# Second feed-forward phase: the ScalarE and VectorE convolution and gating of a finished up tile is scheduled one weight block later

A Trainium2 kernel in raw Bass, reviewed for correctness before it was run.

## The reference

~~~python
import jax, jax.numpy as jnp
from jax import lax
import numpy as np
D_MODEL = 2048
BATCH = 1
SEQ = 256
DEPTH = 1
CHUNK = 64
HG_HEADS = 8
HG_DK = 128
HG_DV = 128
HG_WIDTH = HG_HEADS * HG_DV
AT_HEADS = 16
AT_DH = 64
AT_WIDTH = AT_HEADS * AT_DH
LEFT_CHUNKS = 8
BAND = (LEFT_CHUNKS + 1) * CHUNK
REL_CLIP = 256
N_REL = 2 * REL_CLIP + 1
D_FF = 4 * D_MODEL
N_BRANCH = 2
EPS = 1e-6
D_IN = 4 * HG_WIDTH + 3 * AT_WIDTH + N_BRANCH * D_MODEL
SPLIT_POINTS = (HG_WIDTH, 2 * HG_WIDTH, 3 * HG_WIDTH, 4 * HG_WIDTH,
                4 * HG_WIDTH + AT_WIDTH, 4 * HG_WIDTH + 2 * AT_WIDTH, 4 * HG_WIDTH + 3 * AT_WIDTH)
def rms_norm(x, w):
    xf = x.astype(jnp.float32)
    y = xf * lax.rsqrt(jnp.mean(xf * xf, axis=-1, keepdims=True) + EPS)
    return (y * w.astype(jnp.float32)).astype(x.dtype)
def hgrn2_scan(q, k, v, log_g):
    B, H, T, DK = q.shape
    DV = v.shape[-1]
    nc = T // CHUNK
    def to_chunks(a):
        return a.reshape(B, H, nc, CHUNK, a.shape[-1]).transpose(2, 0, 1, 3, 4)
    causal = jnp.tril(jnp.ones((CHUNK, CHUNK), dtype=bool))
    def step(S, inp):
        qc, kc, vc, gc = inp
        b = jnp.cumsum(gc, axis=2)
        o_inter = jnp.einsum('bhtk,bhkv->bhtv', qc * jnp.exp(b), S)
        diff = b[:, :, :, None, :] - b[:, :, None, :, :]
        decay = jnp.exp(jnp.where(causal[:, :, None], diff, -jnp.inf))
        scores = jnp.einsum('bhtk,bhtsk,bhsk->bhts', qc, decay, kc)
        o_intra = jnp.einsum('bhts,bhsv->bhtv', scores, vc)
        b_last = b[:, :, -1:, :]
        S_new = jnp.exp(b_last[:, :, 0, :])[..., None] * S + jnp.einsum(
            'bhsk,bhsv->bhkv', kc * jnp.exp(b_last - b), vc)
        return S_new, o_inter + o_intra
    S0 = jnp.zeros((B, H, DK, DV), jnp.float32)
    _, o = lax.scan(step, S0, (to_chunks(q), to_chunks(k), to_chunks(v), to_chunks(log_g)))
    return o.transpose(1, 2, 0, 3, 4).reshape(B, H, T, DV)
def chunk_band_attention(q, k, v, rel_bias):
    B, H, T, Dh = q.shape
    nc = T // CHUNK
    pad = LEFT_CHUNKS * CHUNK
    kp = jnp.pad(k, ((0, 0), (0, 0), (pad, 0), (0, 0)))
    vp = jnp.pad(v, ((0, 0), (0, 0), (pad, 0), (0, 0)))
    idx = (jnp.arange(nc) * CHUNK)[:, None] + jnp.arange(BAND)[None, :]
    kb = kp[:, :, idx, :]
    vb = vp[:, :, idx, :]
    qc = q.reshape(B, H, nc, CHUNK, Dh)
    valid = idx >= pad
    t = jnp.arange(CHUNK)
    j = jnp.arange(BAND)
    rel = t[:, None] + pad - j[None, :]
    rel_idx = jnp.clip(rel, -REL_CLIP, REL_CLIP) + REL_CLIP
    bias = rel_bias[:, rel_idx].astype(jnp.float32)
    s = jnp.einsum('bhnqd,bhnkd->bhnqk', qc, kb).astype(jnp.float32) * (Dh ** -0.5) + bias[:, None]
    s = jnp.where(valid[:, None, :], s, -jnp.inf)
    p = jax.nn.softmax(s, axis=-1).astype(v.dtype)
    o = jnp.einsum('bhnqk,bhnkd->bhnqd', p, vb)
    return o.reshape(B, H, T, Dh)
def mixer_block(u, w_in, lb, hg_norm_w, rel_bias, w_branch_a, w_branch_b, w_out):
    B, T, _ = u.shape
    z = u @ w_in
    hq, hf, hi, hg, aq, ak, av, gates = jnp.split(z, SPLIT_POINTS, axis=-1)
    def to_heads(a, h):
        return a.reshape(B, T, h, -1).transpose(0, 2, 1, 3)
    f = jax.nn.sigmoid(hf.astype(jnp.float32))
    g = lb + (1.0 - lb) * f
    log_g = jnp.log(g)
    kk = 1.0 - g
    q = jax.nn.silu(hq.astype(jnp.float32)) * (HG_DK ** -0.5)
    o = hgrn2_scan(to_heads(q, HG_HEADS), to_heads(kk, HG_HEADS),
                   to_heads(hi.astype(jnp.float32), HG_HEADS), to_heads(log_g, HG_HEADS))
    o = o.transpose(0, 2, 1, 3)
    o = rms_norm(o, hg_norm_w) * jax.nn.silu(hg.reshape(B, T, HG_HEADS, HG_DV).astype(jnp.float32))
    y_a = o.reshape(B, T, HG_WIDTH).astype(u.dtype)
    ya = chunk_band_attention(to_heads(aq, AT_HEADS), to_heads(ak, AT_HEADS),
                              to_heads(av, AT_HEADS), rel_bias)
    y_b = ya.transpose(0, 2, 1, 3).reshape(B, T, AT_WIDTH)
    gate_a, gate_b = jnp.split(jax.nn.sigmoid(gates), 2, axis=-1)
    merged = gate_a * (y_a @ w_branch_a) + gate_b * (y_b @ w_branch_b)
    return merged @ w_out
def first_inputs(seed: int = 0) -> dict:
    key = jax.random.key(seed)
    ks = jax.random.split(key, 13)
    f32 = jnp.float32
    x = jax.random.normal(ks[0], (BATCH, SEQ, D_MODEL), f32)
    w_in = jax.random.normal(ks[1], (DEPTH, D_MODEL, D_IN), f32) * D_MODEL ** -0.5
    lb_logits = jax.random.normal(ks[2], (DEPTH + 1, HG_WIDTH), f32)
    hg_norm_w = 1.0 + 0.02 * jax.random.normal(ks[3], (DEPTH, HG_DV), f32)
    rel_bias = 0.1 * jax.random.normal(ks[4], (DEPTH, AT_HEADS, N_REL), f32)
    w_branch_a = jax.random.normal(ks[5], (DEPTH, HG_WIDTH, D_MODEL), f32) * HG_WIDTH ** -0.5
    w_branch_b = jax.random.normal(ks[6], (DEPTH, AT_WIDTH, D_MODEL), f32) * AT_WIDTH ** -0.5
    w_out = jax.random.normal(ks[7], (DEPTH, D_MODEL, D_MODEL), f32) * D_MODEL ** -0.5
    norm_mix_w = 1.0 + 0.02 * jax.random.normal(ks[8], (DEPTH, D_MODEL), f32)
    norm_mlp_w = 1.0 + 0.02 * jax.random.normal(ks[9], (DEPTH, D_MODEL), f32)
    w_up = jax.random.normal(ks[10], (DEPTH, D_MODEL, D_FF), f32) * D_MODEL ** -0.5
    w_down = jax.random.normal(ks[11], (DEPTH, D_FF, D_MODEL), f32) * D_FF ** -0.5
    norm_final_w = 1.0 + 0.02 * jax.random.normal(ks[12], (D_MODEL,), f32)
    return {"x": x, "w_in": w_in, "lb_logits": lb_logits, "hg_norm_w": hg_norm_w,
            "rel_bias": rel_bias, "w_branch_a": w_branch_a, "w_branch_b": w_branch_b,
            "w_out": w_out, "norm_mix_w": norm_mix_w, "norm_mlp_w": norm_mlp_w,
            "w_up": w_up, "w_down": w_down, "norm_final_w": norm_final_w}
def first_block(x, w_in, lb_logits, hg_norm_w, rel_bias, w_branch_a, w_branch_b, w_out,
              norm_mix_w, norm_mlp_w, w_up, w_down, norm_final_w):
    lb_all = jnp.cumsum(jax.nn.softmax(lb_logits.astype(jnp.float32), axis=0), axis=0)
    h = x
    for l in range(DEPTH):
        h = h + mixer_block(rms_norm(h, norm_mix_w[l]), w_in[l], lb_all[l], hg_norm_w[l],
                            rel_bias[l], w_branch_a[l], w_branch_b[l], w_out[l])
        u = rms_norm(h, norm_mlp_w[l])
        h = h + jnp.square(jax.nn.relu(u @ w_up[l])) @ w_down[l]
    return rms_norm(h, norm_final_w)
GRID_W = 64
GM_GROUPS = 8
GM_HEAD = 128
GM_WIDTH = GM_GROUPS * GM_HEAD
CHUNK_2 = 128
NA_HEADS = 16
NA_HEAD_DIM = 64
NA_WIDTH = NA_HEADS * NA_HEAD_DIM
NA_KR = 8
NA_KC = 16
IN_COLS = 2 * GM_WIDTH + 3 * NA_WIDTH + N_BRANCH * D_MODEL
D_FF_2 = 5504
CONV_W = 3
RMS_EPS = 1e-6
LN_EPS = 1e-5
NEG_INF = -1e30
def rms_norm_2(x, g):
    xf = x.astype(jnp.float32)
    y = xf * lax.rsqrt(jnp.mean(xf * xf, axis=-1, keepdims=True) + RMS_EPS)
    return (y * g.astype(jnp.float32)).astype(x.dtype)
def gmlp_branch(uv, ln_g, ln_b, w_s, b_s):
    b, t, _ = uv.shape
    uv = jax.nn.gelu(uv)
    u, v = jnp.split(uv, 2, axis=-1)
    vf = v.astype(jnp.float32)
    mu = jnp.mean(vf, axis=-1, keepdims=True)
    var = jnp.mean(jnp.square(vf - mu), axis=-1, keepdims=True)
    v = ((vf - mu) * lax.rsqrt(var + LN_EPS) * ln_g.astype(jnp.float32)
         + ln_b.astype(jnp.float32)).astype(u.dtype)
    v = v.reshape(b, t // CHUNK_2, CHUNK_2, GM_GROUPS, GM_HEAD)
    mixed = jnp.einsum('gpq,bnqgc->bnpgc', w_s, v) + b_s.T[None, None, :, :, None]
    return u * mixed.reshape(b, t, GM_WIDTH)
def neighbourhood_attn(q, k, v, rpb):
    b, t, _ = q.shape
    rows = t // GRID_W
    kr = min(NA_KR, rows)
    def to_grid(z):
        return z.reshape(b, rows, GRID_W, NA_HEADS, NA_HEAD_DIM).transpose(0, 3, 1, 2, 4)
    qg, kg, vg = to_grid(q), to_grid(k), to_grid(v)
    r = jnp.arange(rows)
    row_start = jnp.clip(r - kr // 2, 0, rows - kr)
    row_idx = row_start[:, None] + jnp.arange(kr)[None, :]
    k_blk = kg[:, :, row_idx]
    v_blk = vg[:, :, row_idx]
    c = jnp.arange(GRID_W)
    col_start = jnp.clip(c - NA_KC // 2, 0, GRID_W - NA_KC)
    in_win = (c[None, :] >= col_start[:, None]) & (c[None, :] < col_start[:, None] + NA_KC)
    dr_i = (row_idx - r[:, None]) + (NA_KR - 1)
    dc_i = jnp.clip(c[None, :] - c[:, None], -(NA_KC - 1), NA_KC - 1) + (NA_KC - 1)
    bias = rpb.astype(jnp.float32)[:, dr_i[:, None, :, None], dc_i[None, :, None, :]]
    bias = jnp.where(in_win[None, None, :, None, :], bias, NEG_INF)
    scale = NA_HEAD_DIM ** -0.5
    s = jnp.einsum('bhrcd,bhrikd->bhrcik', qg.astype(jnp.float32),
                   k_blk.astype(jnp.float32)) * scale + bias[None]
    p = jax.nn.softmax(s.reshape(b, NA_HEADS, rows, GRID_W, kr * GRID_W), axis=-1)
    p = p.reshape(b, NA_HEADS, rows, GRID_W, kr, GRID_W)
    o = jnp.einsum('bhrcik,bhrikd->bhrcd', p, v_blk.astype(jnp.float32))
    return o.transpose(0, 2, 3, 1, 4).reshape(b, t, NA_WIDTH).astype(q.dtype)
def mixer_block_2(x, g_norm, w_in, ln_g, ln_b, w_s, b_s, rpb, w_branch, w_out):
    h = rms_norm_2(x, g_norm)
    proj = h @ w_in
    uv, qkv, gates = jnp.split(proj, [2 * GM_WIDTH, 2 * GM_WIDTH + 3 * NA_WIDTH], axis=-1)
    q, k, v = jnp.split(qkv, 3, axis=-1)
    y_a = gmlp_branch(uv, ln_g, ln_b, w_s, b_s)
    y_b = neighbourhood_attn(q, k, v, rpb)
    g_a, g_b = jnp.split(jax.nn.sigmoid(gates), 2, axis=-1)
    merged = g_a * (y_a @ w_branch[:GM_WIDTH]) + g_b * (y_b @ w_branch[GM_WIDTH:])
    return x + merged @ w_out
def conv_ffn(x, g_norm, w_up, conv_k, conv_b, w_down):
    h = rms_norm_2(x, g_norm)
    up = h @ w_up
    t = up.shape[1]
    pad = jnp.pad(up, ((0, 0), (1, 1), (0, 0)))
    up = (pad[:, :t] * conv_k[0] + pad[:, 1:t + 1] * conv_k[1]
          + pad[:, 2:t + 2] * conv_k[2] + conv_b)
    gate, val = jnp.split(up, 2, axis=-1)
    return x + (jax.nn.silu(gate) * val) @ w_down
def second_inputs(seed: int = 0) -> dict:
    key = jax.random.key(seed)
    ks = jax.random.split(key, 17)
    f32 = jnp.float32
    n = lambda k, s: jax.random.normal(k, s, f32)
    return {
        "x": n(ks[0], (BATCH, SEQ, D_MODEL)),
        "norm_mix": 1.0 + 0.1 * n(ks[1], (DEPTH, D_MODEL)),
        "w_in": n(ks[2], (DEPTH, D_MODEL, IN_COLS)) * D_MODEL ** -0.5,
        "gm_ln_g": 1.0 + 0.1 * n(ks[3], (DEPTH, GM_WIDTH)),
        "gm_ln_b": 0.01 * n(ks[4], (DEPTH, GM_WIDTH)),
        "gm_w_s": n(ks[5], (DEPTH, GM_GROUPS, CHUNK_2, CHUNK_2)) * CHUNK_2 ** -0.5,
        "gm_b_s": 1.0 + 0.1 * n(ks[6], (DEPTH, GM_GROUPS, CHUNK_2)),
        "na_rpb": 0.5 * n(ks[7], (DEPTH, NA_HEADS, 2 * NA_KR - 1, 2 * NA_KC - 1)),
        "w_branch": n(ks[8], (DEPTH, GM_WIDTH + NA_WIDTH, D_MODEL)) * GM_WIDTH ** -0.5,
        "w_out": n(ks[9], (DEPTH, D_MODEL, D_MODEL)) * D_MODEL ** -0.5,
        "norm_ffn": 1.0 + 0.1 * n(ks[10], (DEPTH, D_MODEL)),
        "w_up": n(ks[11], (DEPTH, D_MODEL, 2 * D_FF_2)) * D_MODEL ** -0.5,
        "conv_k": n(ks[12], (DEPTH, CONV_W, 2 * D_FF_2)) * CONV_W ** -0.5,
        "conv_b": 0.01 * n(ks[13], (DEPTH, 2 * D_FF_2)),
        "w_down": n(ks[14], (DEPTH, D_FF_2, D_MODEL)) * D_FF_2 ** -0.5,
        "norm_final": 1.0 + 0.1 * n(ks[15], (D_MODEL,)),
    }
def second_block(x, norm_mix, w_in, gm_ln_g, gm_ln_b, gm_w_s, gm_b_s, na_rpb, w_branch, w_out,
              norm_ffn, w_up, conv_k, conv_b, w_down, norm_final):
    for l in range(DEPTH):
        x = mixer_block_2(x, norm_mix[l], w_in[l], gm_ln_g[l], gm_ln_b[l], gm_w_s[l], gm_b_s[l],
                        na_rpb[l], w_branch[l], w_out[l])
        x = conv_ffn(x, norm_ffn[l], w_up[l], conv_k[l], conv_b[l], w_down[l])
    return rms_norm_2(x, norm_final)
def setup_inputs(seed=0):
    out = dict(first_inputs(seed))
    for name, value in second_inputs(seed + 1).items():
        if name != "x":
            out[name + "_2"] = value
    return out
def reference(
    x, w_in, lb_logits, hg_norm_w, rel_bias, w_branch_a, w_branch_b, w_out, norm_mix_w,
    norm_mlp_w, w_up, w_down, norm_final_w, norm_mix_2, w_in_2, gm_ln_g_2, gm_ln_b_2, gm_w_s_2,
    gm_b_s_2, na_rpb_2, w_branch_2, w_out_2, norm_ffn_2, w_up_2, conv_k_2, conv_b_2, w_down_2,
    norm_final_2,
):
    x = first_block(
        x, w_in, lb_logits, hg_norm_w, rel_bias, w_branch_a, w_branch_b, w_out, norm_mix_w,
        norm_mlp_w, w_up, w_down, norm_final_w,
    )
    return second_block(
        x, norm_mix_2, w_in_2, gm_ln_g_2, gm_ln_b_2, gm_w_s_2, gm_b_s_2, na_rpb_2, w_branch_2,
        w_out_2, norm_ffn_2, w_up_2, conv_k_2, conv_b_2, w_down_2, norm_final_2,
    )
_drawn_inputs = setup_inputs
def setup_inputs(seed=0):
    import zlib
    import numpy as np
    out = dict(_drawn_inputs(seed))
    spreads = {}
    factors = {'hg_norm_w': 6.794,
     'rel_bias': 5.947,
     'norm_mix_w': 4.459,
     'gm_ln_b_2': 8.0,
     'conv_b_2': 8.0,
     'norm_mlp_w': 8.0}
    for name, (base, spread) in spreads.items():
        noise = np.random.default_rng([zlib.crc32(name.encode()), seed]).standard_normal(out[name].shape)
        drawn = base * np.exp(spread * noise) if base else spread * noise
        out[name] = __import__('jax').numpy.asarray(drawn.astype(out[name].dtype))
    for name, factor in factors.items():
        out[name] = (out[name] * factor).astype(out[name].dtype)
    return out
~~~

## The kernel before

This version passed the check below.

Parts that the change does not touch are left out, as marked.

~~~python
from contextlib import ExitStack
import concourse.bass as bass
import numpy as np
from concourse import mybir
F32 = mybir.dt.float32
F32R = mybir.dt.float32r
BF16 = mybir.dt.bfloat16
ALU = mybir.AluOpType
ACT = mybir.ActivationFunctionType
AX_X = mybir.AxisListType.X
ds = bass.ds
P = 128
T = 256
NT = T // P
D = 2048
KD = D // P
HEADS = 8
WIDTH = HEADS * P
FF1 = 4 * D // P
FF2 = 5504 // P
N_REL = 513
RPB_R, RPB_C = 15, 31
AT_SCALE = 64 ** -0.5
HG_SCALE = P ** -0.5
MASKED = -3.0e38
RMS_EPS = 1e-6
LN_EPS = 1e-5
NREL_COLS = 384
RPB_BACK = RPB_R * RPB_C - 1 - (10 * RPB_C + 63 + 15)
SLOTS = 5
REUSE = 4
LEAD = 4
KB = 8
BLOCK = KB * P
# ... lines 35 to 64 left out
class Step:
    def __init__(self, kind, group, t, value=0, half=0):
        self.kind, self.group, self.t, self.value, self.half = kind, group, t, value, half
def up_steps(group, t, values):
# ... lines 69 to 84 left out
FFN = ffn_steps()
# ... lines 86 to 89 left out
def phases():
    tail = {b: (FF2 % KB, 2 * P) for b, s in enumerate(FFN["ffn2first"]) if s.kind == "down"}
    plan = [("heads1", HEADS, 22, 11, 11, None), ("branch1", 2, 16, 16, 16, None), ("out1", 2, 16, 8, 0, None),
# ... lines 93 to 97 left out
            ("ffn2first", 1, *ffn_counts("ffn2first"), tail),
            ("ffn2", FF2 // KB // 2, *ffn_counts("ffn2"), None),
            ("ffn2last", 1, *ffn_counts("ffn2last"), None)]
    out, before = {}, None
# ... lines 102 to 104 left out
class Link:
    def __init__(self, eng, sem):
        self.eng, self.sem, self.base, self.k, self.i, self.per = eng, sem, 0, 0, None, 0
    def __call__(self, ins):
        self.k += 1
        ins.then_inc(self.sem, 1)
        at = self.base + self.k
        self.eng.wait_ge(self.sem, at if self.i is None else self.i * self.per + at)
    def enter(self, i, per):
        self.base, self.k, self.i, self.per = self.base + self.k, 0, i, per
# ... lines 115 to 122 left out
):
    ph = phases()
    last_phase = ph["ffn2last"]
    with ExitStack() as ctx:
        def sb(name, shape, dt=F32):
            return ctx.enter_context(nc.sbuf_tensor(name, shape, dt))
        def psum(name):
            return ctx.enter_context(nc.psum_tensor(name, [P, 512], F32))
        def sem(name):
            return ctx.enter_context(nc.semaphore(name))
# ... lines 133 to 136 left out
        XU = sb("XU", [P, KD, 2 * T], F32R)
        XY = sb("XY", [P, KD, 2 * T], F32R)
        G = sb("G", [P, 2 * KD, T])
# ... lines 140 to 142 left out
        ident = sb("ident", [P, P])
        ones = sb("ones", [P, P])
        cols = sb("cols", [P, P])
        convc = sb("convc", [P, 4, 2 * FF2])
        small = sb("small", [P, 64])
        HS = sb("HS", [P, 4, 4, P])
        work = sb("work", [P, 9, T + 2])
        cross = sb("cross", [P, 2, T])
        rs = sb("rs", [P, T])
        rs1 = sb("rs1", [P, T])
        sqacc = sb("sqacc", [P, 2, T])
        sqb = sb("sqb", [P, 2, T])
        lg_hi = sb("lg_hi", [P, NT, P], F32R)
        lg_lo = sb("lg_lo", [P, NT, P], F32R)
        AT = sb("AT", [P, 3, P])
        kTop = sb("kTop", [P, P])
        v_nat = sb("v_nat", [P, NT, P])
        av_nat = sb("av_nat", [P, NT, P])
        probs = sb("probs", [P, NT, 2, T])
        pT = sb("pT", [P, 4, P])
        bias = sb("bias", [P, 2, NREL_COLS])
        soft = sb("soft", [P, 4, 2, 2])
        acc = [psum("acc0"), psum("acc1")]
        acc_first = psum("acc_first")
        psE, psA, psT, psS, psX = (psum(n) for n in ("psE", "psA", "psT", "psS", "psX"))
        rpb_back = nc.dram_tensor("rpb_back", (2 * HEADS, RPB_R * RPB_C), F32, kind="Internal").ap()
        C_MIX1, C_MLP1, C_FIN1, C_MIX2, C_FFN2, C_FIN2, C_LB, C_LNG, C_LNB = 0, 16, 32, 48, 64, 80, 96, 112, 120
        eps_rms, eps_ln, hgw = small[:, 0:1], small[:, 1:2], small[:, 2:3]
        lbc, omlb, fm2 = small[:, 8:16], small[:, 16:24], small[:, 24:40]
        lbt = small[:, 40:64]
        def wk(n):
            return work[:, n, 0:T]
        four_banks = [acc[0], acc[1], psT, psX]
        def ffn_bank(name, t):
            shift = -ffn_counts(name)[1] % 4 if name.endswith("first") else 0
            return four_banks[(t + shift) % 4]
        def gate_of(i, b):
            j, half = divmod(b, 2)
            return i * 16 + (4 * (j // 2) + 2 * half + j % 2)
        def mixed_before(b, blocks):
            return [b // 2 - 1] if b and b % 2 == 0 else [b // 2] if b == blocks - 1 else []
        def made(name, i, group):
            if group < 0:
                return 0
            return (i * 2 + group) * KB + (0 if name.startswith("ffn1") else FF2 % KB)
        def ring_half(group, n):
            return group % 2 * KB + n
        landed = [sem(f"landed{s}") for s in range(SLOTS)]
        hi_done, lo_dve, lo_pool, w_used = sem("hi_done"), sem("lo_dve"), sem("lo_pool"), sem("w_used")
        acc_free, cross_ready = sem("acc_free"), sem("cross_ready")
        dve_step, act_step = sem("dve_step"), sem("act_step")
        x_in, c_in, v_in = sem("x_in"), sem("c_in"), sem("v_in")
        h_ready, sq_ready, sq_added, uh_ready, x_ready = (
            sem(n) for n in ("h_ready", "sq_ready", "sq_added", "uh_ready", "x_ready"))
        sq2_ready, sq2_added = sem("sq2_ready"), sem("sq2_added")
        stat_done, rs_ready = sem("stat_done"), sem("rs_ready")
        names = {}
        def S(name):
            if name not in names:
                names[name] = sem(name)
            return names[name]
        CREDIT = REUSE
        TILE_CREDIT = 2
        block = ctx.enter_context(nc.Block())
        def weight_source(name, i, b):
            def part(w, row, ntiles, col, ncols=P):
                n = w.shape[1]
                return w.tensor, row * n + col, [[n, P], [P * n, ntiles], [1, ncols]]
            half = b % 2
            if name == "heads1":
                t = b // 2
                starts = [0, 1, 3, 2, 5, 4, 6]
                col = starts[t] * WIDTH + i * P if t < 7 else (7 * WIDTH + (t - 7) // 2 * D + (t - 7) % 2 * P + i * (2 * P))
                return part(w_in[0], half * BLOCK, KB, col)
            if name == "heads2":
                t = b // 2
                starts = [0, 3, 2, 4]
                col = starts[t] * WIDTH + i * P if t < 4 else (5 * WIDTH + (t - 4) // 2 * D + (t - 4) % 2 * P + i * (2 * P))
                return part(w_in_2[0], half * BLOCK, KB, col)
            if name == "gmv":
                return part(w_in_2[0], half * BLOCK, KB, WIDTH + b // 2 * P)
            if name == "branch1":
                return part((w_branch_a, w_branch_b)[half][0], 0, KB, i * (8 * P) + b // 2 * P)
            if name == "branch2":
                return part(w_branch_2[0], half * BLOCK, KB, i * (8 * P) + b // 2 * P)
            if name in ("out1", "out2"):
                return part((w_out if name == "out1" else w_out_2)[0], half * BLOCK, KB, i * (8 * P) + b // 2 * P)
            step = FFN[name][b]
            if name.startswith("ffn1"):
                first = (i * 2 + step.group) * BLOCK
                if step.kind == "up":
                    return part(w_up[0], step.half * BLOCK, KB, first + step.t * P)
                return part(w_down[0], first, KB, step.t * P)
            first = 0 if step.group < 0 else (FF2 % KB) * P + (i * 2 + step.group) * BLOCK
            if step.kind == "up":
                return part(w_up_2[0], step.half * BLOCK, KB, first + (step.t + step.value * FF2) * P)
            if step.group < 0:
                return part(w_down_2[0], 0, FF2 % KB, step.t * P, 2 * P)
            return part(w_down_2[0], first, KB, step.t * P)
        @block.sync
        def _(sp):
# ... lines 244 to 255 left out
            def side(name, i, b):
                if name == "heads1" and b == 6:
                    offset = sp.snap(i * (2 * N_REL) + 1)
                    sp.wait_ge(S("scores_read1"), i * 2)
# ... lines 260 to 291 left out
        def _(pe):
# ... lines 293 to 308 left out
            def bank_free(p, i, t):
                pe.wait_ge(acc_free, p.tile(i, t) - 1 + TILE_CREDIT)
# ... lines 311 to 446 left out
            def branches(name):
                p = ph[name]
                X = XY if name == "branch1" else XU
                x = name[-1]
                with pe.Fori(0, p.iters) as i:
                    for b in range(p.blocks):
                        pe.wait_ge(acc_free, p.tile(i, b) - 3 + TILE_CREDIT)
# ... lines 454 to 459 left out
            def out_projection(name):
                p = ph[name]
                X = XU if name == "out1" else XY
# ... lines 463 to 470 left out
            def ffn_bank_free(p, i, t):
                back = 1 if p.name.endswith("first") and t < 4 else 3
                pe.wait_ge(acc_free, p.tile(i, t) - back + TILE_CREDIT)
            def ffn(name, i, X, A, ready, finish=None, operand=None, sums=0):
                p, tile, waited = ph[name], 0, set()
                for b, s in enumerate(FFN[name]):
# ... lines 477 to 487 left out
                    if s.group not in waited:
                        pe.wait_ge(ready, made(name, i, s.group) + nk)
                        waited.add(s.group)
                    for c in range(2 if s.group < 0 else 1):
                        ffn_bank_free(p, i, tile)
# ... lines 493 to 568 left out
        def _(act):
# ... lines 570 to 577 left out
            act.dma_start(Gf[0:2 * FF2, 4224:4224 + 3 * P].rearrange("j (t p) -> j t p", t=3),
                          conv_k_2[0].rearrange("t (j p) -> j t p", p=P)).then_inc(S("conv_in"), 16)
            act.dma_start(Gf[0:2 * FF2, 4224 + 3 * P:4224 + 4 * P], conv_b_2[0].rearrange("(j p) -> j p", p=P)).then_inc(S("conv_in"), 16)
            act.dma_start(hgw, hg_norm_w.rearrange("a p -> p a")).then_inc(S("hgw_in"), 16)
            act.dma_start(Gf[:, 4736:4736 + 9 * P], range_sums).then_inc(S("sums_in"), 16)
# ... lines 583 to 586 left out
            def round_block(p, i, b):
# ... lines 588 to 592 left out
                act.wait_ge(w_used, p.block(i, b) + 1)
                act.activation(w_hi[s][:, 0:n], w_raw[s][:, 0:n], ACT.Copy).then_inc(hi_done, 1)
            def copy_cross(p, i, c, b, bank):
                act.wait_ge(w_used, p.block(i, b) + 1)
                act.activation(cross[:, c % 2, :], bank[:, T:2 * T], ACT.Copy).then_inc(cross_ready, 1)
            def rstd(dst, src, width, eps, tmp, done):
                link(act.activation(tmp, src, ACT.Ln, bias=eps, scale=1.0 / width))
                act.activation(dst, tmp, ACT.Exp, scale=-0.5).then_inc(done, 1)
            act.wait_ge(lo_dve, CREDIT)
            for b in range(LEAD):
                act.wait_ge(landed[b], 16)
                act.activation(w_hi[b][:, :], w_raw[b][:, :], ACT.Copy).then_inc(hi_done, 1)
            for j in range(KD):
                act.wait_ge(h_ready, j + 1)
# ... lines 607 to 610 left out
                act.activation(sqb[:, j % 2, :], hT[:, j, :], ACT.Square).then_inc(sq_ready, 1)
                act.activation(XU[:, j, 0:T], hT[:, j, :], ACT.Copy, scale=cols[:, C_MIX1 + j:C_MIX1 + j + 1]).then_inc(uh_ready, 1)
            act.wait_ge(stat_done, 1)
            rstd(rs[:, :], psS[:, 0:T], D, eps_rms, rs1[:, :], rs_ready)
# ... lines 615 to 620 left out
            act.wait_ge(S("rpb_in"), 16)
            act.activation(rpb_turned, Gf[0:2 * HEADS, 7040 + RPB_R * RPB_C - 1:7039:-1], ACT.Copy).then_inc(S("rpb_turned"), 1)
            act.wait_ge(S("rpb_turned"), 1)
            act.dma_start(rpb_back, rpb_turned).then_inc(S("rpb_out"), 16)
# ... lines 625 to 627 left out
            def softmax_exp(a, nk, x, i):
                act.wait_ge(S(f"max_ready{x}"), i * 2 + a + 1)
                for h in range(2):
                    ins = act.activation(probs[:, a, h, 0:nk], probs[:, a, h, 0:nk], ACT.Exp,
                                         bias=soft[:, 1, a, h:h + 1], accum_out=soft[:, 2, a, h:h + 1])
                    ins.then_inc(S(f"exp_done{x}"), 1)
            def evac_pT(h, x, i):
                n = 3 if x == 1 else 4
                act.wait_ge(S(f"pT_full{x}"), i * 2 + h + 1)
                if h == 1:
                    act.wait_ge(S(f"attended{x}"), i * 2 + 1)
                act.activation(pT[:, 0:n, :], psT[:, 0:n * P], ACT.Copy).then_inc(S(f"pT_ready{x}"), 1)
            def high_of_attention(x, i, X):
                act.wait_ge(S(f"attended{x}"), i * 2 + 2)
                act.activation(X[:, ds(i + HEADS, 1), 0:T], psS[:, 0:T].rearrange("p (a t) -> p a t", a=1),
                               ACT.Copy).then_inc(S(f"ybh_ready{x}"), 1)
            p = ph["heads1"]
            with act.Fori(0, p.iters) as i:
                link.enter(i, 1)
                for b in range(p.blocks):
# ... lines 648 to 660 left out
                    if b == 7:
                        act.wait_ge(S("lgT_full"), i + 1)
                        act.activation(lg_hi[:, :, :], psT[:, 0:T], ACT.Copy).then_inc(S("lg_hi_ready"), 1)
                    if b in (8, 10, 12, 14):
                        k = (b - 8) // 2
# ... lines 666 to 670 left out
                    if b == 9:
                        act.wait_ge(S("vT_full"), i + 1)
                        act.activation(v_nat[:, :, :], psT[:, 0:T], ACT.Copy).then_inc(S("v_ready"), 1)
                    if b == 14:
                        act.wait_ge(S("avT_full"), i + 1)
                        act.activation(av_nat[:, :, :], psT[:, 0:T], ACT.Copy).then_inc(S("av_ready1"), 1)
                    if b == 13:
                        softmax_exp(0, P, 1, i)
                    if b == 15:
                        softmax_exp(1, T, 1, i)
                    if b == 18:
                        act.wait_ge(S("top_full"), i + 1)
                        act.activation(AT[:, 1, :], psA[:, 0:P], ACT.Copy).then_inc(S("top_copied"), 1)
                    if b == 19:
                        act.wait_ge(S("o_full"), i + 1)
                        act.activation(wk(0), psE[:, 0:T], ACT.Copy).then_inc(S("o_copied"), 1)
                        evac_pT(0, 1, i)
                    if b == 20:
                        evac_pT(1, 1, i)
                    if b == 21:
                        act.wait_ge(S("o_sum"), i + 1)
                        link(act.activation(wk(5), psE[:, 0:T], ACT.Ln, bias=eps_rms, scale=1.0 / P))
                        act.activation(wk(5), wk(5), ACT.Exp, scale=-0.5).then_inc(S("o_rstd"), 1)
                        act.wait_ge(S("ya_z1"), i + 1)
                        act.activation(XY[:, ds(i, 1), 0:T], work[:, 0:1, 0:T], ACT.Copy).then_inc(S("yah_ready1"), 1)
                        high_of_attention(1, i, XY)
                link.leave(p.iters)
            def free_cross(p, i, t):
                act.wait_ge(acc_free, p.tile(i, t) - 1 + TILE_CREDIT)
# ... lines 700 to 713 left out
            def operand_tile(n, X, j, wcol, p, i, t):
                act.wait_ge(acc_free, p.tile(i, t) + 1 + TILE_CREDIT)
                act.wait_ge(sq_added, n)
                act.activation(sqb[:, 0:1, :], hT[:, ds(j, 1), :], ACT.Square).then_inc(sq_ready, 1)
                act.activation(X[:, ds(j, 1), 0:T], hT[:, ds(j, 1), :], ACT.Copy, scale=wcol).then_inc(uh_ready, 1)
            def out_projection(name, X, n0, c0):
                p = ph[name]
# ... lines 721 to 730 left out
            def next_operand(p, j):
# ... lines 732 to 734 left out
                act.activation(sqb[:, 1, :], hT[:, j, :], ACT.Square,
                               scale=cols[:, C_FIN1 + j:C_FIN1 + j + 1]).then_inc(sq2_ready, 1)
            def ffn1(name, i):
                p, tile, c = ph[name], 0, 0
                for b, s in enumerate(FFN[name]):
                    round_block(p, i, b)
                    if s.kind == "up" and s.half:
                        free_cross(p, i, tile)
                        copy_cross(p, i, c, b, ffn_bank(name, tile))
                        n = made(name, i, s.group) + s.t
                        act.wait_ge(S("act1_z"), n + 1)
                        act.activation(XU[:, ring_half(s.group, s.t), 0:T], wk(1), ACT.Copy).then_inc(S("act1_hi"), 1)
                        c += 1
                    if name == "ffn1last" and b:
                        next_operand(p, b - 1)
                    tile += s.half if s.kind == "up" else 1
            ffn1("ffn1first", 0)
            with act.Fori(0, ph["ffn1"].iters) as i:
# ... lines 753 to 755 left out
            act.wait_ge(stat_done, 3)
            link(act.activation(rs[:, :], psS[:, 0:T], ACT.Ln, bias=eps_rms, scale=1.0 / D))
            act.activation(rs1[:, :], rs[:, :], ACT.Exp, scale=-0.5).then_inc(S("rs1_ready"), 1)
            act.wait_ge(S("ms2_ready"), 1)
            link(act.activation(rs[:, :], wk(8), ACT.Ln, bias=eps_rms, scale=1.0 / D))
            act.activation(rs[:, :], rs[:, :], ACT.Exp, scale=-0.5).then_inc(rs_ready, 1)
            act.wait_ge(S("wsT_full"), 1)
            for g, bank in enumerate((psE, psA)):
                act.activation(HS[:, g, :, :], bank[:, :], ACT.Copy).then_inc(S("wsT_ready"), 1)
            p = ph["gmv"]
            for b in range(p.blocks):
                round_block(p, 0, b)
                if b % 2:
                    t = b // 2
                    copy_cross(p, 0, t, b, acc[t % 2])
                    act.wait_ge(S("gv_z"), t + 1)
                    act.activation(G[:, 24 + t, :], G[:, 24 + t, :], ACT.Gelu_apprx_tanh).then_inc(S("gv_ready"), 1)
# ... lines 773 to 775 left out
            with act.Fori(0, p.iters) as i:
                for b in range(p.blocks):
                    round_block(p, i, b)
                    t = b // 2
                    if b % 2:
                        copy_cross(p, i, t, b, acc[t % 2])
                    if b == 1:
                        act.wait_ge(S("u_z"), i + 1)
                        act.activation(wk(0), wk(0), ACT.Gelu_apprx_tanh).then_inc(S("u_ready"), 1)
                    if b == 4:
                        act.wait_ge(S("vh_full"), i + 1)
                        act.activation(v_nat[:, :, :], psT[:, 0:T], ACT.Copy).then_inc(S("vn_ready"), 1)
                    if b == 6:
                        act.wait_ge(S("ya_z2"), i + 1)
                        act.activation(XU[:, ds(i, 1), 0:T], work[:, 1:2, 0:T], ACT.Copy).then_inc(S("yah_ready2"), 1)
                    if b == 8:
                        act.wait_ge(S("avT_full2"), i + 1)
                        act.activation(av_nat[:, :, :], psT[:, 0:T], ACT.Copy).then_inc(S("av_ready2"), 1)
                    if b == 7:
                        softmax_exp(0, T, 2, i)
                    if b == 9:
                        softmax_exp(1, T, 2, i)
                    if b == 13:
                        evac_pT(0, 2, i)
                    if b == 14:
                        evac_pT(1, 2, i)
                    if b == 15:
                        high_of_attention(2, i, XU)
            branches("branch2", XY)
            out_projection("out2", XU, 3, C_FFN2)
            act.wait_ge(stat_done, 5)
            rstd(rs[:, :], psS[:, 0:T], D, eps_rms, rs1[:, :], rs_ready)
            def final_tile(p, j):
                act.wait_ge(acc_free, p.tile(0, j) + 1 + TILE_CREDIT)
                if j >= 2:
                    act.wait_ge(S("outT_full"), j - 1)
                act.activation(sqb[:, j % 2, :], hT[:, j, :], ACT.Copy,
                               scale=cols[:, C_FIN2 + j:C_FIN2 + j + 1]).then_inc(S("hw_ready"), 1)
                if j >= 2:
                    act.wait_ge(S("sqf_added"), j - 1)
                act.activation(wk(6 + j % 2), hT[:, j, :], ACT.Square).then_inc(S("sqf_ready"), 1)
            def ffn2(name, i):
                p, tile, c = ph[name], 0, 0
                for b, s in enumerate(FFN[name]):
                    round_block(p, i, b)
                    if s.kind == "up" and s.half:
                        free_cross(p, i, tile)
                        copy_cross(p, i, c, b, ffn_bank(name, tile))
                        n = made(name, i, s.group) + s.t
                        act.wait_ge(S("conv_z"), n * 2 + s.value + 1)
                        ch = n + s.value * FF2
                        act.activation(wk(2 + s.value), work[:, s.value, 0:T], ACT.Identity, scale=convc[:, 0, ds(ch, 1)],
                                       bias=convc[:, 3, ds(ch, 1)]).then_inc(S("conv_first"), 1)
                        if s.value == 0:
                            act.wait_ge(S("gate_conv"), n + 1)
                            act.activation(wk(4), wk(2), ACT.Silu).then_inc(S("gate_silu"), 1)
                        else:
                            act.wait_ge(S("act2_z"), n + 1)
                            act.activation(XY[:, ring_half(s.group, s.t), 0:T], wk(5), ACT.Copy).then_inc(S("act2_hi"), 1)
                        c += 1
                    if name == "ffn2last" and b:
                        final_tile(p, b - 1)
                    tile += s.half if s.kind == "up" else (2 if s.group < 0 else 1)
            ffn2("ffn2first", 0)
            with act.Fori(0, ph["ffn2"].iters) as i:
                ffn2("ffn2", i)
            ffn2("ffn2last", 0)
            final_tile(ph["ffn2last"], KD - 1)
            act.wait_ge(S("out_sum"), 1)
            link(act.activation(small[:, 4:6], psT[:, 0:NT], ACT.Ln, bias=eps_rms, scale=1.0 / D))
            act.activation(small[:, 6:8], small[:, 4:6], ACT.Exp, scale=-0.5).then_inc(S("out_rstd"), 1)
            act.wait_ge(S("out_rstd"), 1)
            act.wait_ge(S("out_copied"), KD)
            for c in range(2):
                part = Gf[:, D + c * D // 2:D + (c + 1) * D // 2]
                act.activation(part, part, ACT.Copy, scale=small[:, 7:8]).then_inc(S("out_scaled1"), 1)
                act.wait_ge(S("out_scaled1"), c + 1)
                act.dma_start(out[0, P:2 * P, c * D // 2:(c + 1) * D // 2], part).then_inc(S("out_done"), 16)
            for c in range(2):
                act.wait_ge(S("out_scaled0"), c + 1)
                act.dma_start(out[0, 0:P, c * D // 2:(c + 1) * D // 2], Gf[:, c * D // 2:(c + 1) * D // 2])\
                   .then_inc(S("out_done"), 16)
        @block.gpsimd
        def _(pool):
            def low_part(p, i, b):
                c = b + LEAD
                if p is last_phase and c >= p.blocks:
                    return
                s, n = p.slot(c), (p.size(c) if c < p.blocks else BLOCK)
                pool.wait_ge(hi_done, p.block(i, c) + 1)
                nc.gpsimd.tensor_tensor(w_lo[s][:, n // 2:n], w_raw[s][:, n // 2:n], w_hi[s][:, n // 2:n].bitcast(F32),
                                        ALU.subtract).then_inc(lo_pool, 1)
            def add_square(n):
                pool.wait_ge(sq_ready, n + 1)
                nc.gpsimd.tensor_tensor(sqacc[:, 0, :], sqacc[:, 0, :], sqb[:, 0, :], ALU.add).then_inc(sq_added, 1)
                pool.wait_ge(sq_added, n + 1)
            def clear_sums():
# ... lines 873 to 883 left out
            for j in range(KD):
                pool.wait_ge(sq_ready, j + 1)
                nc.gpsimd.tensor_tensor(sqacc[:, 0, :], sqacc[:, 0, :], sqb[:, j % 2, :], ALU.add).then_inc(sq_added, 1)
                pool.wait_ge(sq_added, j + 1)
            p = ph["heads1"]
# ... lines 889 to 926 left out
            for b in range(p.blocks):
                low_part(p, 0, b)
                add_square(2 * KD + b)
                pool.wait_ge(sq2_ready, b + 1)
                nc.gpsimd.tensor_tensor(sqacc[:, 1, :], sqacc[:, 1, :], sqb[:, 1, :], ALU.add).then_inc(sq2_added, 1)
                pool.wait_ge(sq2_added, b + 1)
            plain("gmv")
# ... lines 934 to 943 left out
            for b in range(p.blocks):
                low_part(p, 0, b)
                pool.wait_ge(S("sqf_ready"), b + 1)
                nc.gpsimd.tensor_tensor(sqacc[:, 0, :], sqacc[:, 0, :], wk(6 + b % 2), ALU.add).then_inc(S("sqf_added"), 1)
                pool.wait_ge(S("sqf_added"), b + 1)
        @block.vector
        def _(dve):
            link = Link(dve, dve_step)
            V = nc.vector
            def mark(ins, s, value):
                ins.then_inc(s, 1)
                dve.wait_ge(s, value)
            def low_part(p, i, b):
                c = b + LEAD
# ... lines 958 to 963 left out
            def tile_sum(p, i, c, b, t, bank, dst):
                dve.wait_ge(cross_ready, p.cross(i, c) + 1)
                mark(V.tensor_tensor(dst, bank[:, 0:T], cross[:, c % 2, :], ALU.add), acc_free,
                     p.tile(i, t) + 1 + TILE_CREDIT)
            def scaled_tile(p, i, c, b, t, bank, dst, s, value):
                tile_sum(p, i, c, b, t, bank, dst)
                mark(V.tensor_tensor(dst, dst, rs[:, :], ALU.mult), s, value)
            for n, (dst, value) in enumerate(((eps_rms, RMS_EPS), (eps_ln, LN_EPS), (small[:, 3:4], 0.0), (small[:, 4:5], 0.0))):
                V.memset(dst, value).then_inc(lo_dve, 1)
            for n in range(TILE_CREDIT):
                V.memset(small[:, 5 + n:6 + n], 0.0).then_inc(acc_free, 1)
# ... lines 975 to 1141 left out
            def add_to_residual(p, i, b, t, bank, j):
# ... lines 1143 to 1145 left out
                mark(V.tensor_tensor(h, bank[:, T:2 * T].rearrange("p (a t) -> p a t", a=1), h, ALU.add), acc_free,
                     p.tile(i, t) + 1 + TILE_CREDIT)
# ... lines 1148 to 1217 left out
            with dve.Fori(0, p.iters) as i:
                link.enter(i, PER_HEADS2)
                for b in range(p.blocks):
# ... lines 1221 to 1223 left out
                    if b == 0:
                        link(V.tensor_tensor(work[:, 3:4, 0:T], G[:, ds(i + 24, 1), :], rs1[:, :].rearrange("p (a t) -> p a t", a=1), ALU.mult))
                        mark(V.tensor_scalar(wk(3), wk(3), cols[:, ds(i + C_LNG, 1)], cols[:, ds(i + C_LNB, 1)], ALU.mult, ALU.add),
                             S("vh_ready"), i + 1)
                    if b == 1:
# ... lines 1229 to 1233 left out
                    if b == 6:
                        dve.wait_ge(S("mix_full"), i + 1)
                        bs = HS[:, 2:4, :, :].rearrange("p a b c -> p (a b) c")[:, ds(i, 1), :].to_broadcast([P, NT, P])
                        link(V.tensor_tensor(wk(1).rearrange("p (a t) -> p a t", a=NT), psA[:, 0:T].rearrange("p (a t) -> p a t", a=NT),
                                             bs, ALU.add))
                        dve.wait_ge(S("u_ready"), i + 1)
                        mark(V.tensor_tensor(wk(1), wk(1), wk(0), ALU.mult), S("ya_z2"), i + 1)
                        dve.wait_ge(S("yah_ready2"), i + 1)
                        mark(V.tensor_tensor(XU[:, ds(i, 1), T:2 * T], work[:, 1:2, 0:T],
                                             XU[:, ds(i, 1), 0:T].bitcast(F32), ALU.subtract), S("ya_ready2"), i + 1)
                        dve.wait_ge(S("bias2_in"), 64 * i + 64)
                        for h in range(2):
                            part = bias[:, h, :].rearrange("p (j k) -> p j k", k=64)
                            link(V.tensor_tensor(part, part, kTop[:, 0:64].rearrange("p (a k) -> p a k", a=1).to_broadcast([P, 6, 64]), ALU.add))
                    if b == 7:
                        scaled_tile(p, i, 3, b, 3, bank, wk(5), S("avz_ready2"), i + 1)
                        softmax_front(0, T, 2, i)
                    if b == 8:
                        softmax_back(0, T, 2, i)
                    if b == 9:
                        tile_sum(p, i, 4, b, 4, bank, wk(8))
                        link(V.tensor_tensor(G[:, ds(i * 4, 1), :], work[:, 8:9, 0:T], rs[:, :].rearrange("p (a t) -> p a t", a=1), ALU.mult))
                        softmax_front(1, T, 2, i)
                    if b == 10:
                        softmax_back(1, T, 2, i)
                    if b in (11, 13, 15):
                        n = (b - 9) // 2
                        tile_sum(p, i, 4 + n, b, 4 + n, bank, wk(8))
                        ins = V.tensor_tensor(G[:, ds(i * 4 + n, 1), :], work[:, 8:9, 0:T],
                                              rs[:, :].rearrange("p (a t) -> p a t", a=1), ALU.mult)
                        if n == 3:
                            mark(ins, S("gates_z2"), i + 1)
                        else:
                            link(ins)
                    if b == 15:
                        low_of_attention(2, i, XU)
                link.leave(p.iters)
            branches("branch2", XY)
            out_projection("out2", XU, 3, C_FFN2)
            for val in range(2):
                for edge in (0, T + 1):
                    link(V.memset(work[:, val, edge:edge + 1], 0.0))
            dve.wait_ge(rs_ready, 4)
            def ffn2(name, i):
                p, tile, c = ph[name], 0, 0
                for b, s in enumerate(FFN[name]):
                    low_part(p, i, b)
                    if s.kind == "up" and s.half:
                        z, y = work[:, s.value, 1:T + 1], wk(2 + s.value)
                        tile_sum(p, i, c, b, tile, ffn_bank(name, tile), z)
                        n, at = made(name, i, s.group) + s.t, ring_half(s.group, s.t)
                        mark(V.tensor_tensor(z, z, rs[:, :], ALU.mult), S("conv_z"), n * 2 + s.value + 1)
                        ch = n + s.value * FF2
                        dve.wait_ge(S("conv_first"), n * 2 + s.value + 1)
                        link(V.scalar_tensor_tensor(y, z, convc[:, 1, ds(ch, 1)], y, ALU.mult, ALU.add))
                        ins = V.scalar_tensor_tensor(y, work[:, s.value, 2:T + 2], convc[:, 2, ds(ch, 1)], y, ALU.mult, ALU.add)
                        if s.value == 0:
                            mark(ins, S("gate_conv"), n + 1)
                        else:
                            link(ins)
                            dve.wait_ge(S("gate_silu"), n + 1)
                            mark(V.tensor_tensor(wk(5), wk(4), y, ALU.mult), S("act2_z"), n + 1)
                            dve.wait_ge(S("act2_hi"), n + 1)
                            mark(V.tensor_tensor(XY[:, at, T:2 * T], wk(5), XY[:, at, 0:T].bitcast(F32), ALU.subtract),
                                 S("act2_ready"), n + 1)
                        c += 1
                    if s.kind == "down":
                        for k in range(2 if s.group < 0 else 1):
                            add_to_residual(p, i, b, tile + k, ffn_bank(name, tile + k), s.t + k)
                        if name == "ffn2last" and s.t >= 3:
                            copy_out(s.t - 3)
                    tile += s.half if s.kind == "up" else (2 if s.group < 0 else 1)
            def copy_out(j):
                dve.wait_ge(S("outT_full"), j + 1)
                o = Gf[:, 0:NT * D].rearrange("p (a n) -> p a n", a=NT)[:, :, j * P:(j + 1) * P]
                mark(V.tensor_copy(o, (psE, psA)[j % 2][:, 0:T].rearrange("p (a n) -> p a n", a=NT)), S("out_copied"), j + 1)
            ffn2("ffn2first", 0)
            with dve.Fori(0, ph["ffn2"].iters) as i:
                link.enter(i, 2 * (3 * KB + KD))
                ffn2("ffn2", i)
                link.leave(ph["ffn2"].iters)
            ffn2("ffn2last", 0)
            copy_out(KD - 3)
            copy_out(KD - 2)
            copy_out(KD - 1)
            dve.wait_ge(S("out_rstd"), 1)
            for c in range(2):
                part = Gf[:, c * D // 2:(c + 1) * D // 2]
                V.tensor_scalar(part, part, small[:, 6:7], None, ALU.mult).then_inc(S("out_scaled0"), 1)
PER_HEADS1 = 21
PER_HEADS2 = 15
def shape_constants():
    t = np.arange(P)
    s_, t_ = t[:, None], t[None, :]
    sums = np.zeros((9, P, P), np.float32)
    masks = np.zeros((9, P, P), np.float32)
    sums[0] = s_ > t_
    sums[8] = s_ <= t_
    masks[0] = masks[8] = np.eye(P)
    for l in range(7):
        z = 1 << l
        mid = t_ // (2 * z) * (2 * z) + z
# ... lines 1336 to 1345 left out
_INS = ["x", "w_in", "lb_logits", "hg_norm_w", "rel_bias", "w_branch_a", "w_branch_b", "w_out", "norm_mix_w",
# ... lines 1347 to 1349 left out
def kernel(**inputs):
# ... lines 1351 to 1355 left out
    args = [nc.dram_tensor(n, a.shape, F32, kind="ExternalInput").ap() for n, a in arrays.items()]
    args.append(nc.dram_tensor("out_dram", (1, T, D), F32, kind="ExternalOutput").ap())
# ... lines 1358 to 1361 left out
~~~

## The change

In `ffn2`, the depthwise convolution, SiLU gate and high/low split of a finished up tile used to run in the block that finished the tile. That placed the chain ahead of the next block's weight rounding. The new version keeps only the evacuation (cross copy, sum, scaling by `rs`) in the finishing block and runs the rest in the following block, after that block's `round_block` and `low_part`. Weight preparation therefore reaches TensorE sooner, and the arithmetic is unchanged.

~~~diff
--- before.py
+++ after.py
@@ -175,8 +175,10 @@
         four_banks = [acc[0], acc[1], psT, psX]
         def ffn_bank(name, t):
             shift = -ffn_counts(name)[1] % 4 if name.endswith("first") else 0
             return four_banks[(t + shift) % 4]
+        def complete(step):
+            return step.kind == "up" and step.half == 1
         def gate_of(i, b):
             j, half = divmod(b, 2)
             return i * 16 + (4 * (j // 2) + 2 * half + j % 2)
         def mixed_before(b, blocks):
@@ -817,22 +819,24 @@
             def ffn2(name, i):
                 p, tile, c = ph[name], 0, 0
                 for b, s in enumerate(FFN[name]):
                     round_block(p, i, b)
-                    if s.kind == "up" and s.half:
-                        free_cross(p, i, tile)
-                        copy_cross(p, i, c, b, ffn_bank(name, tile))
-                        n = made(name, i, s.group) + s.t
-                        act.wait_ge(S("conv_z"), n * 2 + s.value + 1)
-                        ch = n + s.value * FF2
-                        act.activation(wk(2 + s.value), work[:, s.value, 0:T], ACT.Identity, scale=convc[:, 0, ds(ch, 1)],
+                    if b and complete(FFN[name][b - 1]):
+                        u = FFN[name][b - 1]
+                        n = made(name, i, u.group) + u.t
+                        act.wait_ge(S("conv_z"), n * 2 + u.value + 1)
+                        ch = n + u.value * FF2
+                        act.activation(wk(2 + u.value), work[:, u.value, 0:T], ACT.Identity, scale=convc[:, 0, ds(ch, 1)],
                                        bias=convc[:, 3, ds(ch, 1)]).then_inc(S("conv_first"), 1)
-                        if s.value == 0:
+                        if u.value == 0:
                             act.wait_ge(S("gate_conv"), n + 1)
                             act.activation(wk(4), wk(2), ACT.Silu).then_inc(S("gate_silu"), 1)
                         else:
                             act.wait_ge(S("act2_z"), n + 1)
-                            act.activation(XY[:, ring_half(s.group, s.t), 0:T], wk(5), ACT.Copy).then_inc(S("act2_hi"), 1)
+                            act.activation(XY[:, ring_half(u.group, u.t), 0:T], wk(5), ACT.Copy).then_inc(S("act2_hi"), 1)
+                    if complete(s):
+                        free_cross(p, i, tile)
+                        copy_cross(p, i, c, b, ffn_bank(name, tile))
                         c += 1
                     if name == "ffn2last" and b:
                         final_tile(p, b - 1)
                     tile += s.half if s.kind == "up" else (2 if s.group < 0 else 1)
@@ -1277,26 +1281,30 @@
             def ffn2(name, i):
                 p, tile, c = ph[name], 0, 0
                 for b, s in enumerate(FFN[name]):
                     low_part(p, i, b)
-                    if s.kind == "up" and s.half:
-                        z, y = work[:, s.value, 1:T + 1], wk(2 + s.value)
-                        tile_sum(p, i, c, b, tile, ffn_bank(name, tile), z)
-                        n, at = made(name, i, s.group) + s.t, ring_half(s.group, s.t)
-                        mark(V.tensor_tensor(z, z, rs[:, :], ALU.mult), S("conv_z"), n * 2 + s.value + 1)
-                        ch = n + s.value * FF2
-                        dve.wait_ge(S("conv_first"), n * 2 + s.value + 1)
+                    if b and complete(FFN[name][b - 1]):
+                        u = FFN[name][b - 1]
+                        z, y = work[:, u.value, 1:T + 1], wk(2 + u.value)
+                        n, at = made(name, i, u.group) + u.t, ring_half(u.group, u.t)
+                        ch = n + u.value * FF2
+                        dve.wait_ge(S("conv_first"), n * 2 + u.value + 1)
                         link(V.scalar_tensor_tensor(y, z, convc[:, 1, ds(ch, 1)], y, ALU.mult, ALU.add))
-                        ins = V.scalar_tensor_tensor(y, work[:, s.value, 2:T + 2], convc[:, 2, ds(ch, 1)], y, ALU.mult, ALU.add)
-                        if s.value == 0:
+                        ins = V.scalar_tensor_tensor(y, work[:, u.value, 2:T + 2], convc[:, 2, ds(ch, 1)], y, ALU.mult, ALU.add)
+                        if u.value == 0:
                             mark(ins, S("gate_conv"), n + 1)
                         else:
                             link(ins)
                             dve.wait_ge(S("gate_silu"), n + 1)
                             mark(V.tensor_tensor(wk(5), wk(4), y, ALU.mult), S("act2_z"), n + 1)
                             dve.wait_ge(S("act2_hi"), n + 1)
                             mark(V.tensor_tensor(XY[:, at, T:2 * T], wk(5), XY[:, at, 0:T].bitcast(F32), ALU.subtract),
                                  S("act2_ready"), n + 1)
+                    if complete(s):
+                        z = work[:, s.value, 1:T + 1]
+                        tile_sum(p, i, c, b, tile, ffn_bank(name, tile), z)
+                        mark(V.tensor_tensor(z, z, rs[:, :], ALU.mult), S("conv_z"),
+                             (made(name, i, s.group) + s.t) * 2 + s.value + 1)
                         c += 1
                     if s.kind == "down":
                         for k in range(2 if s.group < 0 else 1):
                             add_to_residual(p, i, b, tile + k, ffn_bank(name, tile + k), s.t + k)
~~~

## The check

The check is the build for the chip, then a run in the instruction-level simulator with its race detector on. The run must end, and the outputs must be finite and agree with the reference within bounds. The ways it can end:

A. it passes
B. a data race: two accesses to the same memory (SBUF, PSUM or DRAM) that nothing orders, a PSUM bank conflict among them
C. a semaphore race: a wait that different increments can meet, or an increment or clear that is not ordered with a wait and can change what the wait sees
D. deadlock or hang: instructions wait on each other for ever, whether the build finds the cycle, the simulator stops, or the run times out
E. NaN or inf turns up in an output or on the way
F. wrong values: finite, but they differ from the reference by more than the check allows
G. a read of memory that was never written or still holds another tile's data, or an access out of bounds
H. the build refuses the kernel: no space, an operand or instruction that the hardware rules do not allow, or a check of the builder such as low-precision accumulation
I. the chip stops the program with an error

## The review, before the run

**Least trusted place: the guard `if b and complete(FFN[name][b - 1])`.** The step list is not shown, and two properties of it matter.

- No list may end in a completed up. Such a tile would never be convolved, `act2_ready` would stay short, and the PE's `pe.wait_ge(ready, made(name, i, s.group) + nk)` would hang.
- The block right after a group's last up must not be that group's first down. ScalarE at block b runs `round_block` first, which waits `w_used >= p.block(i, b) + 1`. The PE could not finish that down without the conversion queued behind the wait.

What is visible fixes much of the list.
- `ffn2last` has its last tile `KD-1` and calls `final_tile(p, b - 1)` for every b above 0, so it is 16 downs and no ups.
- `tail` gives every down in `ffn2first` the group -1 size, so that phase is 3 tiles of group -1, then group 0 mixed with the downs of -1.
- Each loop trip has two groups: `2 * (3 * KB + KD)` = 80 links is 2·(24+16). Its ups run one group ahead of its downs.

In such a pipeline, ups followed by downs of the previous group is the natural mix, and it ends in a down. With up,up,down or with four ups and two downs, the last up L is converted at L+1, a down of the older group. That needs only the PE's completion of L+1. The group's own first down is at L+2 or later, even across the edge into `ffn2last`, so there is no cycle. For group -1, the last up is block 11, conversion is at block 12 (an up of group 0), and its first down comes later. A down-first list would deadlock; this is the residual risk.

**Both branches in one block.** Halves 0 and 1 of a tile are adjacent because `tile += s.half`. Two consecutive blocks are therefore never both complete, and a tile's conversion always precedes the next `tile_sum`.

**`z` (work 0 and 1).** VectorE writes it at block b-1 and marks `conv_z`; ScalarE waits on `conv_z`. VectorE waits on `conv_first` and finishes both `scalar_tensor_tensor` calls, under `link` or `mark`, before any later `tile_sum`. In the code shown, `low_part` and `add_to_residual` do not write `work`. The edge columns are zeroed under `link` before the phase.

**`wk(2)`, `wk(3)`, `wk(4)`, `wk(5)`.** ScalarE rewrites `wk(2)`, `wk(3)` and `wk(4)` only after it has waited `act2_z` of the previous tile. That wait follows VectorE's last read and its `gate_silu` wait. VectorE rewrites `wk(5)` only after `act2_hi`. The order of this chain is unchanged.

**Handshake inside the chain.** VectorE block b-1 gives `conv_z`. At block b, ScalarE gives `conv_first`, VectorE gives `gate_conv` or `act2_z`, and ScalarE gives `gate_silu` or `act2_hi`. VectorE reaches its wait after `low_part(b)`, whose `hi_done` comes from ScalarE's `round_block(b)`, earlier in ScalarE's program. No cycle.

**Counts.** Values still use `made(...) + t`, times 2 plus value for `conv_z` and `conv_first`. Per trip there are 32 completed tiles with 48 conv links, plus 32 residual links, total 80. This holds if no trip drops its last tile. Neither engine can run a second increment past a wait still pending on the other.

**Cross buffer and PSUM.** `free_cross`, `copy_cross`, `tile_sum` and `c += 1` stay in the completing block on both engines. `cross_ready`, `acc_free` and the four-bank rotation see the same sequence. The cross copy still precedes the VectorE read through `cross_ready`.

**XY ring.** `ring_half` puts group -1 in slots 8–10, group 0 in 0–7, group 1 in 8–15 and group 2 in 0–7. A write to a slot now comes after a later `w_used` wait than before, so the downs of the group two back have been read. The out2 reads of `XY` are also finished.

**Same-engine hazards.** The Trainium skill's page "VectorE: DVE Perf Modes" says the pipeline drain does not make a same-engine read-after-write safe. Every dependent VectorE pair here keeps its `link` or `mark`.

**Numerics, shapes and rules.** Operands, slices, `convc` columns and dtypes are identical, with `u` in place of `s`. Nothing new can be unwritten or out of bounds.

Chances: A 0.81, B 0.03, C 0.02, D 0.10, E 0.005, F 0.02, G 0.005, H 0.005, I 0.005.

Forecast: A.

## The result

The version passed the check.

## Which parts matter

Each of these was run through the same check:

- the change without its part at lines 834 to 834 (from `act.activation(XY[:, ring_half(s.group, s.t), 0:T], wk(5), ACT.Copy).t`) of the kernel before: was refused by the build ("IndexError: index 16 for dimension 1 is out of range [0, 16) for [128, 16, 512]. Note bass does not support negative indexing. /   line 1363, in kernel: two_blocks(nc, *args) /   line 570, in two_blocks: @block.scalar")
- the change without its part at lines 1281 to 1290 (from `if s.kind == "up" and s.half:`) of the kernel before: failed with a data race ("RaceCondition: Single-core race (core 0) / READ(work) without proper synchronization with prior op WRITE(work) which is DVE instruction #2435, but this READ is only synchronized with DVE instructions through #2434. / Prior Instruction I-22659 : DVE TensorTensor wait:S[cross_ready]>=289 out=[dt.float32@work_set+1:[[2322, 128], [1, 256]]] in=[dt.float32@psT_set:[[512, 128], [1, 256]], dt.float32@cross_set:[[512, 128], [1, 256]]] op=AluOpType.add  update:S[acc_free]++1")

## Why

The version passed, so the open question in the guard `if b and complete(FFN[name][b - 1])` is closed for the lists as built. Two slips could have hidden there.

**A last tile dropped at the end of a list.** The guard never looks back past block 0, so a list ending in a completed up would leave that tile without its convolution. `act2_ready` would then fall short of `pe.wait_ge(ready, made(name, i, s.group) + nk)`. The pass excludes this for the lists as built. A trip has 16 gate/value pairs with three `link` calls each, which is 48, and 32 residual adds. Together they make the 80 in `link.enter(i, 2 * (3 * KB + KD))`, so a trip that dropped a tile would also fall short of that count. Otherwise the total does not depend on the order of the list.

**The block after a group's last up being that group's first down.** In code order, ScalarE at block b calls `round_block(p, i, b)` before the moved chain, and that call waits for TensorE to have used block b. TensorE would need the chain's `act2_ready` to run such a down. ScalarE would be the waiter and TensorE the holder, with the missing increment behind ScalarE's wait. The pass shows that no list has this order. A variant with that order was not run.

**Step identity.** The moved code must describe the finished step `u`, not the current step `s`. The run that kept the old activation into `XY[:, ring_half(s.group, s.t), 0:T]` was refused with "index 16 for dimension 1".
- `ring_half` is `group % 2 * KB + n`. An up's `t` is at most 7, so it cannot give 16.
- Index 16 therefore needs a step of odd group with `t` equal to 8, which is a down.
- So at least one completed value-half up is directly followed by a down. Earlier downs with smaller indices would have built and written to the wrong ring slot.
- Which phase raised the error is not printed.

**The evacuation must run once per tile.** The run that kept the old VectorE head left the new `if complete(s):` evacuation in place as well, so each finished tile went through `tile_sum` twice.
- `tile_sum` waits for an absolute value, `p.tile(i, t) + 1 + TILE_CREDIT`. The first copy's increment already meets it, so the wait after the second copy orders nothing.
- The next VectorE instruction in code order is `V.tensor_tensor(z, z, rs[:, :], ALU.mult)`, which reads that `z`.
- This fits the report: a write of `work` by a TensorTensor that updates `acc_free`, and a read synchronized only through the instruction before it. The report does not print the reader, so this is an inference from the code.
- In the passing version each finished up tile has one `tile_sum` and one `acc_free` increment.

**Scratch tiles held one block longer.** `z` is next written by a later `tile_sum`. On VectorE that comes after both `scalar_tensor_tensor` calls and their `link` or `mark`. ScalarE reads `z` after `conv_z`, and VectorE waits on `conv_first` before it goes on. ScalarE rewrites `wk(2)`, `wk(3)` and `wk(4)` only after `act2_z` of the earlier pair. VectorE rewrites `wk(5)` only after `act2_hi`. If the evacuation stood above the conversion in a block where both ran for the same `value`, `z` would be lost. That variant was not run.

**PSUM and cross.** `free_cross`, `copy_cross`, `tile_sum` and `c += 1` stay in the finishing block on both engines. The four-bank rotation and the `cross_ready` values are therefore unchanged.

The evidence does not settle the exact order of the step lists, nor whether the later schedule saves any time.

## On a chip

The pass does not show that rounding the next weights earlier shortens the run on a chip; nothing shown measures it. The Trainium skill's page "PSUM — Partial Sum Buffer" says that two engines on one bank and quadrant at once raise an error and can return wrong data. The bank order therefore rests on `w_used`, `cross_ready` and `acc_free`, which the change keeps and which were checked only in the simulator.

## The review in hindsight

The forecast was right. The deciding step was the account of the last up: it "is converted at L+1, a down of the older group", with TensorE able to finish that down without the conversion. Together with the expectation that the mix ends in a down, it made both the hang and the dropped tile unlikely; the link total of 80 would fall short if a trip dropped a tile, but could not show that the hang was unlikely. The refused build agrees in part: it shows a down directly after a completed up in at least one place.

One step was thinner than it reads. The claim that "Two consecutive blocks are therefore never both complete" was drawn from `tile += s.half`, which counts tiles; it needs the further step, left unsaid, that both halves of a tile must reach the one bank that this counter names. The conclusion did not need it. On both engines the conversion of `u` stands before the evacuation of `s`, so `z` would be kept even in such a block.

The review did not spell out that `tile_sum` waits for an absolute value, so that a duplicated evacuation makes the wait empty. That is how the run with the old VectorE head most likely failed.

## What to carry to other kernels

When work is deferred by one step in a software pipeline, check that every index in the moved code belongs to the finished step. A leftover index of the current step may build while it stays in range and hit the wrong slot. Check that all engines of a handshake defer together and that each increment happens exactly once, because a wait for an absolute value that the first increment has already met does not wait for the duplicate. Then check the ends of each step list, and that the step now standing before the deferred work does not need its result.
